# A change to a kernel

A Trainium2 kernel in Tile. Each change is traced through the code before it is run; then its result is given, and at the end why.

## The inputs

From the reference program:

~~~python
D_MODEL = 1024
BATCH = 1
SEQ = 512
DEPTH = 1
CHUNK = 64
MIX_A_WIDTH = D_MODEL // 2
MIX_B_WIDTH = D_MODEL - MIX_A_WIDTH
A_GROUPS = 8
A_GROUP_DIM = MIX_A_WIDTH // A_GROUPS
A_BLOCK = 128
B_HEADS = 8
B_HEAD_DIM = MIX_B_WIDTH // B_HEADS
B_LEFT_CHUNKS = 8
B_BAND = (B_LEFT_CHUNKS + 1) * CHUNK
REL_CLIP = 128
PEER_HEADS = 8
PEER_NKEYS = 128
PEER_EXPERTS = PEER_NKEYS * PEER_NKEYS
PEER_QDIM = 256
PEER_HALF = PEER_QDIM // 2
PEER_TOPK = 16
PEER_TOKEN_BLOCK = 128
IN_COLS = 2 * MIX_A_WIDTH + 3 * MIX_B_WIDTH
EPS = 1e-6
NEG_INF = -1e30
kernel_name = "hybrid_gmlp_chunkattn_peer_block"
_drawn_inputs = setup_inputs
def setup_inputs(seed: int = 0) -> dict:
    key = jax.random.key(seed)
    ks = jax.random.split(key, 16)
    f32 = jnp.float32
    nrm = lambda k, shape, sc: jax.random.normal(k, shape, f32) * sc
    return {
        "x": nrm(ks[0], (BATCH, SEQ, D_MODEL), 1.0),
        "ln_mix_g": 1.0 + nrm(ks[1], (DEPTH, D_MODEL), 0.02),
        "w_in": nrm(ks[2], (DEPTH, D_MODEL, IN_COLS), D_MODEL ** -0.5),
        "gmlp_norm_g": 1.0 + nrm(ks[3], (DEPTH, MIX_A_WIDTH), 0.02),
        "gmlp_w_s": nrm(ks[4], (DEPTH, A_GROUPS, A_BLOCK, A_BLOCK), A_BLOCK ** -0.5),
        "gmlp_b_s": 1.0 + nrm(ks[5], (DEPTH, A_GROUPS, A_BLOCK), 0.1),
        "q_norm_g": 1.0 + nrm(ks[6], (DEPTH, B_HEAD_DIM), 0.02),
        "k_norm_g": 1.0 + nrm(ks[7], (DEPTH, B_HEAD_DIM), 0.02),
        "rel_bias": nrm(ks[8], (DEPTH, B_HEADS, 2 * REL_CLIP + 1), 0.1),
        "w_out": nrm(ks[9], (DEPTH, D_MODEL, D_MODEL), D_MODEL ** -0.5),
        "ln_ffn_g": 1.0 + nrm(ks[10], (DEPTH, D_MODEL), 0.02),
        "peer_w_query": nrm(ks[11], (DEPTH, D_MODEL, PEER_HEADS * PEER_QDIM), D_MODEL ** -0.5),
        "peer_sub_keys": nrm(ks[12], (DEPTH, PEER_HEADS, 2, PEER_NKEYS, PEER_HALF), PEER_HALF ** -0.5),
        "peer_u": nrm(ks[13], (DEPTH, PEER_EXPERTS, D_MODEL), D_MODEL ** -0.5),
        "peer_v": nrm(ks[14], (DEPTH, PEER_EXPERTS, D_MODEL), 0.1),
    }
def setup_inputs(seed=0):
    import zlib
    import numpy as np
    out = dict(_drawn_inputs(seed))
    spreads = {}
    factors = {'ln_mix_g': 3.742,
     'gmlp_norm_g': 23.152,
     'q_norm_g': 8.0,
     'k_norm_g': 8.0,
     'rel_bias': 23.138,
     'ln_ffn_g': 64.0,
     'gmlp_b_s': 3.573}
    for name, (base, spread) in spreads.items():
        noise = np.random.default_rng([zlib.crc32(name.encode()), seed]).standard_normal(out[name].shape)
        drawn = base * np.exp(spread * noise) if base else spread * noise
        out[name] = __import__('jax').numpy.asarray(drawn.astype(out[name].dtype))
    for name, factor in factors.items():
        out[name] = (out[name] * factor).astype(out[name].dtype)
    return out
~~~

## The kernel

This version passes the check below.

~~~python
import itertools
from contextlib import ExitStack
import concourse.bass as bass
import concourse.tile as tile
from concourse import mybir
from concourse.masks import make_identity
F32 = mybir.dt.float32
F32R = mybir.dt.float32r
BF16 = mybir.dt.bfloat16
I32 = mybir.dt.int32
U32 = mybir.dt.uint32
AF = mybir.ActivationFunctionType
ALU = mybir.AluOpType
AX = mybir.AxisListType
PSUM = bass.MemoryType.PSUM
DRAM = bass.MemoryType.DRAM
P = 128
D = 1024
S = 512
TT = S // P
KT = D // P
WA = 512
HB = 8
NH = 8
TOPK = 16
NK = 128
CH = 256
CW = 512
EPS = 1e-6
LOW = -3.0e38
NPAIR = [TOPK // (i + 1) for i in range(TOPK)]
NCAND = sum(NPAIR)
POFF = [sum(NPAIR[:i]) for i in range(TOPK)]
ROWS = [(i, NPAIR.index(n) + NPAIR.count(n)) for i, n in enumerate(NPAIR) if NPAIR.index(n) == i]
GT = 1
UX = 64
ND = TT - GT
T0 = GT * P
NDT = ND * P
NDU = NDT - UX
HS = NH * TOPK // 2
NB = 128
BC = 2
NCHK = NB // BC
ORDER = [*range(GT, TT), *range(GT)]
LAG = 3
RAW = 3
HI = 5
LO = 5
ROW = 4
ROWE = 4
LAGE = 3
BRIDGE = 8
EARLY = 3
LEAD = 2
ON_ACT = 2
AHEAD = 23
LAST = 3
SOME = 14
FILL = 1
DELAY = 6
SLACK = 4
PRIO = 400
PARTS = 4
ROUTE = 5
GB = 8
TC = 8
TG = 16
NG = NDT // TG
def bcast_rows(ap, n):
    return bass.AP(tensor=ap.tensor, offset=ap.offset, ap=[[0, P], [1, n]])
def hybrid_block(tc, x, ln1, w_in, gng, wsT, bsb, qkg, bias, w_out, ln2, wq, skT, uT, ud, vd, out):
    nc = tc.nc
    ctx = ExitStack()
    with ctx:
        const = ctx.enter_context(tc.tile_pool(name="const", bufs=1))
        wst = ctx.enter_context(tc.tile_pool(name="wst", bufs=2))
        ps_u = ctx.enter_context(tc.tile_pool(name="ps_u", bufs=2, space=PSUM))
        psa_ctx = ExitStack()
        ps_a = psa_ctx.enter_context(tc.tile_pool(name="ps_a", bufs=6, space=PSUM))
        dram = ctx.enter_context(tc.tile_pool(name="dram", bufs=1, space=DRAM))
        def pu():
            return ps_u.tile([P, 512], F32, name="pu", tag="pu")
        def pa():
            return ps_a.tile([P, 512], F32, name="pa", tag="pa")
        def big(tag, dt, bufs):
            return wst.tile([P, 1024], dt, name=tag, tag=tag, bufs=bufs)
        ident = const.tile([P, P], F32, name="ident")
        make_identity(nc, ident)
        iota_k = const.tile([P, P], F32, name="iota_k")
        nc.gpsimd.iota(iota_k, pattern=[[1, P]], base=0, channel_multiplier=0,
                       allow_small_or_imprecise_dtypes=True)
        loads = []
        def load_split(src, eng=nc.vector, **dims):
            raw = big("raw", F32, RAW)
            hi = big("hi", F32R, HI)
            lo = big("lo", F32R, LO)
            fold = (lambda v: v.rearrange("p (a b) -> p a b", **dims)) if dims else (lambda v: v)
            load = nc.sync.dma_start(fold(raw), src)
            loads[:] = [getattr(load, "ins", load)]
            nc.scalar.activation(hi, raw, AF.Copy)
            eng.tensor_tensor(lo, raw, hi.bitcast(F32), op=ALU.subtract)
            return fold(hi), fold(lo)
        def chunk_of(w, c, ch=CH, eng=nc.vector):
            n = 1024 // ch
            parts = [load_split(w[j * n * P:(j + 1) * n * P, c * ch:(c + 1) * ch]
                                .rearrange("(k p) n -> p k n", p=P), eng, b=ch) for j in range(KT // n)]
            def at(k, cols=slice(0, ch)):
                return tuple(v[:, k % n, cols] for v in parts[k // n])
            return at
        def mm3(ps, lh, rh, first, last):
            nc.tensor.matmul(ps, lh[0], rh[0], start=first, stop=False)
            nc.tensor.matmul(ps, lh[0], rh[1], start=False, stop=False)
            nc.tensor.matmul(ps, lh[1], rh[0], start=False, stop=last)
        def rms_scale(pool, ss, n, w):
            r = pool.tile([P, w], F32, name="rstd", tag=f"rstd{w}", bufs=2)
            nc.vector.tensor_scalar(r, ss, 1.0 / n, EPS, op0=ALU.mult, op1=ALU.add)
            nc.scalar.activation(r, r, AF.Sqrt)
            nc.vector.reciprocal(r, r)
            return r
        def norm_transposed(pool, tiles, gain, hi, lo, ts_=range(TT)):
            xs = {}
            for t in ts_:
                ss = pool.tile([P, 1], F32, name="ss", tag="ss", bufs=4)
                junk = pool.tile([P, D], BF16, name="junk", tag="junk", bufs=2)
                nc.scalar.activation(junk, tiles[t], AF.Square, accum_out=ss)
                r = rms_scale(pool, ss, D, 1)
                xt = pool.tile([P, D], F32, name="xs", tag="xs", bufs=4)
                nc.vector.scalar_tensor_tensor(xt, tiles[t], r, gain, op0=ALU.mult, op1=ALU.mult)
                xs[t] = xt
                for j in range(2):
                    ps = pa()
                    for k in range(4):
                        nc.tensor.transpose(ps[:, k * P:(k + 1) * P], xt[:, (4 * j + k) * P:(4 * j + k + 1) * P],
                                            ident)
                    to = (slice(None), slice(4 * j, 4 * j + 4), slice(t * P, (t + 1) * P))
                    pv = ps.rearrange("p (k t) -> p k t", t=P)
                    nc.scalar.copy(hi[to], pv)
                    nc.vector.tensor_tensor(lo[to], pv, hi[to].bitcast(F32), op=ALU.subtract)
            return xs
        x_r = x.rearrange("(t p) d -> t p d", p=P)
        out_r = out.rearrange("(t p) d -> t p d", p=P)
        xn_ctx = ExitStack()
        xn = xn_ctx.enter_context(tc.tile_pool(name="xn", bufs=1))
        xh = xn.tile([P, KT, S], F32R, name="xh", tag="xh", bufs=1)
        xl = xn.tile([P, KT, S], F32R, name="xl", tag="xl", bufs=1)
        xm_ctx = ExitStack()
        xm = xm_ctx.enter_context(tc.tile_pool(name="xm", bufs=1))
        mh = xm.tile([P, KT, S], F32R, name="mh")
        ml = xm.tile([P, KT, S], F32R, name="ml")
        pre_ctx = ExitStack()
        pre = pre_ctx.enter_context(tc.tile_pool(name="pre", bufs=1))
        qkT = pre.tile([P, 8, S], F32, name="qkT")
        v_sb = [pre.tile([P, WA], F32, name=f"v_sb{t}") for t in range(TT)]
        vn = [pre.tile([P, WA], F32, name=f"vn{t}") for t in range(TT)]
        ugT = pre.tile([P, 4, S], F32, name="ugT")
        def token_major(lh, ll, w, evac, by_tile=False):
            if by_tile:
                for t in by_tile:
                    ps = pu()
                    tok = slice(t * P, (t + 1) * P)
                    for k in range(KT):
                        mm3(ps, (lh[:, k, tok], ll[:, k, tok]), w(k), k == 0, k == KT - 1)
                    evac(t, ps)
                return
            pss = [pa() if t < 3 else pu() for t in range(TT)]
            for k in range(KT):
                for t in range(TT):
                    tok = slice(t * P, (t + 1) * P)
                    mm3(pss[t], (lh[:, k, tok], ll[:, k, tok]), w(k), k == 0, k == KT - 1)
            for t in range(TT):
                evac(t, pss[t])
        with tc.tile_pool(name="prea", bufs=1) as prea:
            warm = prea.tile([P, 1], F32, name="warm")
            nc.vector.memset(warm, 1.0)
            nc.scalar.activation(warm, warm, AF.Sqrt)
            g1 = prea.tile([P, D], F32, name="g1")
            x_t = []
            for t in range(TT):
                xt = prea.tile([P, D], F32, name="x_t", tag="xq", bufs=4)
                if t == 0:
                    nc.sync.dma_start(xt[:, 0:512], x_r[t][:, 0:512])
                    nc.scalar.dma_start(xt[:, 512:D], x_r[t][:, 512:D])
                    nc.sync.dma_start(g1, bcast_rows(ln1, D))
                else:
                    nc.sync.dma_start(xt, x_r[t])
                x_t.append(xt)
                if t == 0:
                    w0 = chunk_of(w_in, 2 * WA // CW, CW)
            qkgt = const.tile([P, 2], F32, name="qkgt")
            nc.sync.dma_start(qkgt, qkg)
            nc.vector.tensor_scalar(qkgt[:, 0:1], qkgt[:, 0:1], 0.125, None, op0=ALU.mult)
            norm_transposed(prea, x_t, g1, xh, xl)
            qk = [prea.tile([P, D], F32, name="qk", tag="xq", bufs=4) for t in range(TT)]
            token_major(xh, xl, w0, lambda t, ps: nc.scalar.copy(qk[t][:, 0:CW], ps), range(TT))
            token_major(xh, xl, chunk_of(w_in, 2 * WA // CW + 1, CW),
                        lambda t, ps: nc.scalar.copy(qk[t][:, CW:2 * CW], ps))
            wv = chunk_of(w_in, 4 * WA // CW, CW)
            for t in range(TT):
                sq = prea.tile([P, D], F32, name="sq", tag="xs", bufs=4)
                nc.scalar.activation(sq, qk[t], AF.Square)
                ss = prea.tile([P, 16], F32, name="ssh", tag="ssh", bufs=2)
                nc.vector.reduce_sum(ss, sq.rearrange("p (h d) -> p h d", d=64), axis=AX.X)
                r = rms_scale(prea, ss, 64, 16)
                qn = prea.tile([P, D], F32, name="qn", tag="xs", bufs=4)
                nc.vector.tensor_tensor(qn.rearrange("p (h d) -> p h d", d=64),
                                        qk[t].rearrange("p (h d) -> p h d", d=64),
                                        r[:, :, None].to_broadcast([P, 16, 64]), op=ALU.mult)
                ps = pu()
                tok = slice(t * P, (t + 1) * P)
                for k in range(KT):
                    mm3(ps, (xh[:, k, tok], xl[:, k, tok]), wv(k), k == 0, k == KT - 1)
                nc.scalar.copy(v_sb[t], ps)
                for half in range(2):
                    ps = pa()
                    for j in range(4):
                        nc.tensor.transpose(ps[:, j * P:(j + 1) * P],
                                            qn[:, (4 * half + j) * P:(4 * half + j + 1) * P], ident)
                    nc.scalar.activation(qkT[:, 4 * half:4 * half + 4, t * P:(t + 1) * P],
                                         ps.rearrange("p (j t) -> p j t", t=P), AF.Copy,
                                         scale=qkgt[:, half:half + 1])
        with tc.tile_pool(name="preb", bufs=1) as preb:
            wst_t = preb.tile([P, 8, P], F32, name="wst_t")
            nc.sync.dma_start(wst_t, wsT)
            nc.gpsimd.memset(wst_t[64:128, :, 0:64], 0.0)
            bst = preb.tile([P, 4, P], F32, name="bst")
            nc.sync.dma_start(bst, bsb)
            gngt = preb.tile([P, WA], F32, name="gngt")
            nc.gpsimd.dma_start(gngt, bcast_rows(gng, WA))
            def rows_of(h):
                return slice((h % 2) * 64, (h % 2) * 64 + 64)
            bts, sts, pes, pTs, pvs = [], {}, {}, {}, {}
            for h in range(HB):
                bt = preb.tile([P, S], F32, name=f"bt{h}")
                nc.sync.dma_start(bt, bias[h])
                nc.gpsimd.memset(bt[0:64, 448:512], -1.0e30)
                bts.append(bt)
            def scores(t, hs):
                if hs[0] == 0:
                    sts[t] = preb.tile([P, 2, HB], F32, name="st", tag="st", bufs=2)
                nk = (t + 1) * P
                pss = []
                for h in hs:
                    rows = rows_of(h)
                    ps = pa()
                    nc.tensor.matmul(ps[:, :nk], qkT[rows, h // 2, t * P:(t + 1) * P],
                                     qkT[rows, 4 + h // 2, :nk], start=True, stop=True)
                    pss.append(ps)
                for h, ps in zip(hs, pss):
                    weights(t, h, ps)
            def weights(t, h, ps):
                st = sts[t]
                nk = (t + 1) * P
                sc = preb.tile([P, S], F32, name="sc", tag="sc", bufs=2)
                nc.vector.tensor_tensor_reduce(sc[:, :nk], ps[:, :nk], bts[h][:, S - nk:], -1.0, -LOW,
                                               op0=ALU.add, op1=ALU.min, accum_out=st[:, 0, h:h + 1])
                pe = preb.tile([P, S], F32, name="pe", tag="pe", bufs=2 * LAG + 1)
                nc.scalar.activation(pe[:, :nk], sc[:, :nk], AF.Exp, scale=-1.0, bias=st[:, 0, h:h + 1],
                                     accum_out=st[:, 1, h:h + 1])
                nc.vector.reciprocal(st[:, 1, h:h + 1], st[:, 1, h:h + 1])
                nc.vector.tensor_scalar(pe[:, :nk], pe[:, :nk], st[:, 1, h:h + 1], None, op0=ALU.mult)
                pes[t, h] = pe
            def transposed(t, h):
                pe = pes.pop((t, h))
                nk = (t + 1) * P
                pt = pu()
                for j in range(t + 1):
                    nc.tensor.transpose(pt[:, j * P:(j + 1) * P], pe[:, j * P:(j + 1) * P], ident)
                pT = preb.tile([P, S], F32, name="pT", tag="pT", bufs=3)
                nc.scalar.copy(pT[:, :nk], pt[:, :nk])
                pTs[t, h] = pT
            def values(t, hs):
                if hs[0] == 0:
                    pvs[t] = pa()
                pv = pvs[t]
                pair = slice(hs[0] // 2 * P, (hs[0] // 2 + 1) * P)
                pTh = [pTs.pop((t, h)) for h in hs]
                for j in range(t + 1):
                    for h, pT in zip(hs, pTh):
                        nc.tensor.matmul(pv[rows_of(h), pair], v_sb[j][:, h * 64:(h + 1) * 64],
                                         pT[:, j * P:(j + 1) * P], start=j == 0, stop=j == t)
            def mixed(t):
                to = (slice(None), slice(4, 8), slice(t * P, (t + 1) * P))
                pv = pvs.pop(t).rearrange("p (k t) -> p k t", t=P)
                nc.scalar.copy(mh[to], pv)
                nc.vector.tensor_tensor(ml[to], pv, mh[to].bitcast(F32), op=ALU.subtract)
            def gate_values():
                token_major(xh, xl, chunk_of(w_in, WA // CW, CW),
                            lambda t, ps: nc.vector.tensor_copy(vn[t], ps))
                for t in range(TT):
                    nc.scalar.activation(vn[t], vn[t], AF.Gelu_apprx_tanh)
                for t in range(TT):
                    ss = preb.tile([P, 1], F32, name="ss", tag="ss", bufs=4)
                    junk = preb.tile([P, WA], BF16, name="junk", tag="junk", bufs=2)
                    nc.scalar.activation(junk, vn[t], AF.Square, accum_out=ss)
                    r = rms_scale(preb, ss, WA, 1)
                    nc.vector.scalar_tensor_tensor(vn[t], vn[t], r, gngt, op0=ALU.mult, op1=ALU.mult)
            def gated():
                for c in range(2):
                    w = chunk_of(w_in, c)
                    for m in range(2):
                        ps = pa()
                        for k in range(KT):
                            mm3(ps, w(k, slice(m * P, (m + 1) * P)), (xh[:, k, :], xl[:, k, :]),
                                k == 0, k == KT - 1)
                            if k % 4 == 3:
                                if k == KT - 1:
                                    nc.vector.tensor_copy(ugT[:, 2 * c + m, :], ps)
                                yield
            def spatial():
                for t in range(TT):
                    ps = pa()
                    for g in range(8):
                        nc.tensor.matmul(ps[(g % 2) * 64:(g % 2) * 64 + 64, (g // 2) * P:(g // 2 + 1) * P],
                                         vn[t][:, g * 64:(g + 1) * 64], wst_t[:, g, :], start=True, stop=True)
                    nc.vector.tensor_tensor(vn[t].rearrange("p (g i) -> p g i", i=P),
                                            ps.rearrange("p (g i) -> p g i", i=P), bst, op=ALU.add)
                    yield
            def gated_values():
                nc.scalar.activation(ugT, ugT, AF.Gelu_apprx_tanh)
                for t in range(TT):
                    tok = slice(t * P, (t + 1) * P)
                    a = vn[t].rearrange("p (g i) -> p g i", i=P)
                    nc.vector.tensor_tensor(a, a, ugT[:, :, tok], op=ALU.mult)
                    nc.scalar.activation(mh[:, 0:4, tok], a, AF.Copy)
                    nc.vector.tensor_tensor(ml[:, 0:4, tok], a, mh[:, 0:4, tok].bitcast(F32), op=ALU.subtract)
            gate_values()
            fill = itertools.chain(gated(), spatial())
            steps = [(t, (h, h + 1)) for t in range(TT) for h in range(0, HB, 2)]
            with tc.manual_schedule(engines={mybir.EngineType.PE}):
                for i in range(len(steps) + LAG + 3):
                    if i < len(steps):
                        scores(*steps[i])
                    next(fill, None)
                    if i == len(steps) - 1:
                        gated_values()
                    if 0 <= i - LAG < len(steps):
                        t, hs = steps[i - LAG]
                        for h in hs:
                            transposed(t, h)
                    if 0 <= i - LAG - 1 < len(steps):
                        t, hs = steps[i - LAG - 1]
                        values(t, hs)
                    if 0 <= i - LAG - 2 < len(steps) and steps[i - LAG - 2][1][1] == HB - 1:
                        mixed(steps[i - LAG - 2][0])
                for _ in fill:
                    pass
        pre_ctx.close()
        xbp = ctx.enter_context(tc.tile_pool(name="xbp", bufs=1, side="right"))
        xch = xbp.tile([P, KT, NDU], F32R, name="xch")
        xcl = xbp.tile([P, KT, NDU], F32R, name="xcl")
        xbh = xn.tile([P, KT, S], F32R, name="xbh", tag="xh", bufs=1)
        xbl = xn.tile([P, KT, S], F32R, name="xbl", tag="xl", bufs=1)
        x2d = dram.tile([TT, P, D], F32, name="x2d")
        xbd = dram.tile([2, P, D], F32, name="xbd")
        with tc.tile_pool(name="prec", bufs=1) as preb:
            g2row = preb.tile([P, D], F32, name="g2row")
            nc.gpsimd.dma_start(g2row, bcast_rows(ln2, D))
            x2 = []
            for t in range(TT):
                xt = preb.tile([P, D], F32, name="x2", tag="x2", bufs=TT)
                nc.sync.dma_start(xt, x_r[t])
                x2.append(xt)
            def residual(c):
                cs = slice(c * CW, (c + 1) * CW)
                return lambda t, ps: nc.vector.tensor_tensor(x2[t][:, cs], x2[t][:, cs], ps, op=ALU.add)
            token_major(mh, ml, chunk_of(w_out, 0, CW), residual(0))
            token_major(mh, ml, chunk_of(w_out, 1, CW), residual(1), ORDER)
            for t in ORDER:
                nc.sync.dma_start(x2d[t], x2[t])
            with tc.high_priority(offset=PRIO):
                xs = norm_transposed(preb, x2, g2row, xbh, xbl, ORDER)
            nc.sync.dma_start(xbd[0], xs[0])
            nc.sync.dma_start(xbd[1], xs[TT - 1])
        xm_ctx.close()
        psa_ctx.close()
        ps_x = ctx.enter_context(tc.tile_pool(name="ps_x", bufs=1, space=PSUM))
        ps_a = ctx.enter_context(tc.tile_pool(name="ps_b", bufs=4, space=PSUM))
        def px():
            return ps_x.tile([P, D], F32, name="px", tag="px")
        rt = ctx.enter_context(tc.tile_pool(name="rt", bufs=1, side="right"))
        eidx = rt.tile([P, TT, NH * TOPK], F32, name="eidx")
        gate = rt.tile([P, TT, NH * TOPK], F32, name="gate")
        eint = rt.tile([P, NH * TOPK], I32, name="eint")
        hw = rt.tile([P, NH * TOPK], F32, name="hw")
        actp = ctx.enter_context(tc.tile_pool(name="actp", bufs=1, side="right"))
        acts = {}
        gat_ctx = ExitStack()
        gat = gat_ctx.enter_context(tc.tile_pool(name="gat", bufs=1, side="right"))
        xbu = px()
        row = gat.tile([P, D], F32, name="rowe", tag="rowe", bufs=ROWE)
        for i in range(P // UX):
            nc.sync.dma_start(row[i * UX:(i + 1) * UX, :], xbd[1, P - UX:, :])
        nc.scalar.copy(xbu[:, 0:512], row[:, 0:512])
        nc.scalar.copy(xbu[:, 512:], row[:, 512:])
        eu = gat.tile([P, HS], F32, name="eu")
        eui = gat.tile([P, HS], I32, name="eui")
        du = gat.tile([P, HS], F32, name="du")
        dots = gat.tile([P, NH // 2, 2, TOPK], F32, name="dots")
        early, issued = [], []
        def gather_early(n):
            for j in early[:n]:
                row = gat.tile([P, D], F32, name="rowe", tag="rowe", bufs=ROWE)
                nc.gpsimd.indirect_dma_start(out=row, out_offset=None, in_=ud,
                                             in_offset=bass.IndirectOffsetOnAxis(ap=eui[:, j:j + 1], axis=0))
                issued.append((j, row))
            del early[:n]
        def dots_early(lag):
            while len(issued) > lag:
                j, row = issued.pop(0)
                nc.vector.scalar_tensor_tensor(row, row, 1.0, xbu, op0=ALU.mult, op1=ALU.mult,
                                               accum_out=du[:, j:j + 1])
        def indices_early(h):
            js = slice(h // 2 * TOPK, (h // 2 + 1) * TOPK)
            nc.gpsimd.dma_start(eu[0:P - UX, js], eidx[P - UX:P, TT - 1, (h + 1) * TOPK:(h + 2) * TOPK])
            nc.scalar.copy(eu[P - UX:P, js], eidx[P - UX:P, TT - 1, h * TOPK:(h + 1) * TOPK])
        def ready_early(h):
            js = slice(h // 2 * TOPK, (h // 2 + 1) * TOPK)
            nc.scalar.copy(eui[:, js], eu[:, js])
            early.extend(range(js.start, js.stop))
        def weights_early(part):
            own = slice(P - UX, P)
            d = du.rearrange("p (a k) -> p a k", k=TOPK)
            if part == 0:
                nc.vector.tensor_copy(dots[own, :, 0, :], d[own])
                nc.gpsimd.dma_start(dots[own, :, 1, :], d[0:P - UX])
            else:
                nc.scalar.activation(dots[own], dots[own], AF.Gelu_apprx_tanh)
                nc.vector.tensor_tensor(gate[own, TT - 1, :], gate[own, TT - 1, :],
                                        dots[own].rearrange("p a b k -> p (a b k)"), op=ALU.mult)
        ready, begun, more = [], [], []
        def split_tile(i, eng):
            c, b = divmod(i, BC)
            if b == 0:
                slot = c % (AHEAD + 1)
                acts[c] = (actp if slot < SOME else more[0]).tile([P, BC, NDU], F32, name="act", tag=f"act{slot}")
            ready.append((c, b, load_split(uT[i], eng, b=P)))
        def multiply_tile(whole=False):
            c, b, (hi, lo) = ready.pop(0)
            ps = pu()
            for k in range(KT):
                x2 = (xbh[:, k, T0:T0 + NDU], xbl[:, k, T0:T0 + NDU]) if whole else (xch[:, k, :], xcl[:, k, :])
                mm3(ps[:, :NDU], (hi[:, k, :], lo[:, k, :]), x2, k == 0, k == KT - 1)
            begun.append((c, b, ps))
        def activate_tile():
            c, b, ps = begun.pop(0)
            nc.scalar.activation(acts[c][:, b, :], ps[:, :NDU], AF.Gelu_apprx_tanh)
        def first_products(i, n, eng=nc.vector, whole=False):
            for j in range(i, i + n):
                split_tile(j, eng)
                multiply_tile(whole)
                activate_tile()
                yield
        bits = rt.tile([P, 6], U32, name="bits")
        for i in range(6):
            nc.vector.memset(bits[:, i:i + 1], 1 << i)
        routing = ExitStack()
        rq = routing.enter_context(tc.tile_pool(name="rq", bufs=1))
        s0d = dram.tile([NH, P, 2 * NK], F32, name="s0d")
        def top16(val, pos, src, scratch):
            nc.vector.max(val[:, 0:8], src)
            nc.vector.max_index(pos[:, 0:8], val[:, 0:8], src)
            nc.vector.match_replace(scratch, val[:, 0:8], src, LOW)
            nc.vector.max(val[:, 8:16], scratch)
            nc.vector.max_index(pos[:, 8:16], val[:, 8:16], scratch)
        def keys(pool, n):
            return (pool.tile([P, 2, n, 2, TOPK], F32, name="top", tag="top", bufs=2),
                    pool.tile([P, n, 2, TOPK], U32, name="pos", tag="pos", bufs=2))
        def best_keys(pool, top, pos, u, p2, src):
            rep = pool.tile([P, NK], F32, name="rep", tag="rep", bufs=2)
            top16(top[:, 0, u, p2, :], pos[:, u, p2, :], src, rep)
        def pairs(pool, top, pos, n):
            nc.scalar.activation(top[:, 1, :, 0, :], pos[:, :, 0, :], AF.Copy, scale=float(NK))
            nc.scalar.copy(top[:, 1, :, 1, :], pos[:, :, 1, :])
            cand = pool.tile([P, 2, n, NCAND], F32, name="cand", tag="cand", bufs=2)
            a = top.rearrange("p a t q r -> p (a t) q r")
            c = cand.rearrange("p a t n -> p (a t) n")
            for i, j in ROWS:
                m, w = j - i, NPAIR[i]
                full = [P, 2 * n, m, w]
                nc.vector.tensor_tensor(c[:, :, POFF[i]:POFF[i] + m * w].rearrange("p c (m n) -> p c m n", n=w),
                                        a[:, :, 1, None, 0:w].to_broadcast(full),
                                        a[:, :, 0, i:j, None].to_broadcast(full), op=ALU.add)
            return cand
        def choose(pool, cand, n, best, to, mask, tree):
            nc.gpsimd.tensor_copy(tree, cand[:, 1, :, None, 0:32].to_broadcast([P, n, TOPK, 32]))
            bpos = pool.tile([P, n, TOPK], U32, name="bpos", tag="bpos", bufs=2)
            for t in range(n):
                rep = pool.tile([P, NCAND], F32, name="rep2", tag="rep2", bufs=2)
                top16(best[:, t, :], bpos[:, t, :], cand[:, 0, t, :], rep)
            nc.vector.tensor_tensor(mask.rearrange("p (l n) -> p l n", l=6),
                                    bpos.rearrange("p t k -> p (t k)")[:, None, :]
                                    .to_broadcast([P, 6, n * TOPK]),
                                    bits[:, :, None].to_broadcast([P, 6, n * TOPK]), op=ALU.bitwise_and)
            mask = mask.rearrange("p (l t k) -> p l t k", t=n, k=TOPK)
            for i in reversed(range(6)):
                if i == 5:
                    m = NCAND - 32
                    other = cand[:, 1, :, None, 32:NCAND].to_broadcast([P, n, TOPK, m])
                else:
                    m = 1 << i
                    other = tree[:, :, :, m:2 * m]
                nc.vector.copy_predicated(tree[:, :, :, 0:m],
                                          mask[:, i, :, :, None].to_broadcast([P, n, TOPK, m]), other)
            nc.vector.tensor_copy(to, tree[:, :, :, 0])
        def softmax(pool, best, n):
            full = [P, n, TOPK]
            ex = pool.tile(full, F32, name="ex")
            nc.vector.tensor_tensor(ex, best, best[:, :, 0:1].to_broadcast(full), op=ALU.subtract)
            nc.scalar.activation(ex, ex, AF.Exp)
            zs = pool.tile([P, n], F32, name="zs")
            nc.vector.reduce_sum(zs, ex, axis=AX.X)
            nc.vector.reciprocal(zs, zs)
            nc.vector.tensor_tensor(best, ex, zs[:, :, None].to_broadcast(full), op=ALU.mult)
        def candidates(h):
            w = chunk_of(wq, h, eng=nc.gpsimd)
            skt = rq.tile([P, 2, NK], F32, name="skt", tag="skt", bufs=2)
            nc.sync.dma_start(skt, skT[:, 2 * h:2 * h + 2, :])
            top, pos = keys(rq, ND)
            qts = []
            for p2 in range(2):
                ps = pa()
                for k in range(KT):
                    mm3(ps, w(k, slice(p2 * P, (p2 + 1) * P)), (xbh[:, k, :], xbl[:, k, :]),
                        k == 0, k == KT - 1)
                qt = rq.tile([P, S], F32, name="qt", tag="qt", bufs=2)
                nc.scalar.copy(qt, ps)
                qts.append(qt)
            fill = first_products((len(acts)) * BC, FILL * BC, nc.gpsimd, True)
            next(fill, None)
            s0 = rq.tile([P, 2, NK], F32, name="s0", tag="s0", bufs=2)
            for p2 in range(2):
                sp = pa()
                for t in range(TT):
                    nc.tensor.matmul(sp[:, t * P:(t + 1) * P], qts[p2][:, t * P:(t + 1) * P],
                                     skt[:, p2, :], start=True, stop=True)
                sc = rq.tile([P, ND, NK], F32, name="scr", tag="scr", bufs=2)
                nc.scalar.copy(sc, sp.rearrange("p (t n) -> p t n", n=NK)[:, GT:, :])
                nc.scalar.copy(s0[:, p2, :], sp[:, 0:NK])
                for t in range(ND):
                    best_keys(rq, top, pos, t, p2, sc[:, t, :])
            nc.scalar.dma_start(s0d[h], s0.rearrange("p a n -> p (a n)"))
            for _ in fill:
                pass
            return pairs(rq, top, pos, ND)
        for _ in first_products(0, BC, nc.vector, True):
            pass
        cands = []
        for h in range(NH + 1):
            if h > 2 and h % 2 == 1:
                ready_early(h - 3)
            dots_early(0)
            gather_early(EARLY)
            if h < NH:
                cands.append(candidates(h))
            else:
                for _ in first_products(len(acts) * BC, BRIDGE, nc.gpsimd, True):
                    pass
            if h > 0:
                hs = slice((h - 1) * TOPK, h * TOPK)
                mask = pa()[:, 0:6 * ND * TOPK].bitcast(U32)
                tree = rq.tile([P, ND, TOPK, 32], F32, name="tree", tag="tree", bufs=1)
                choose(rq, cands.pop(0), ND, gate[:, GT:, hs], eidx[:, GT:, hs], mask, tree)
                if h % 2 == 0:
                    indices_early(h - 2)
            if h == 4:
                nc.gpsimd.tensor_copy(xch, xbh[:, :, T0:T0 + NDU])
                nc.gpsimd.tensor_copy(xcl, xbl[:, :, T0:T0 + NDU])
        softmax(rq, gate[:, GT:, :].rearrange("p t (h k) -> p (t h) k", k=TOPK), ND * NH)
        ready_early(NH - 2)
        routing.close()
        xn_ctx.close()
        gd = dram.tile([NB // GB, P, NG, GB * TG], F32, name="gd")
        more.append(ctx.enter_context(tc.tile_pool(name="more", bufs=1)))
        gp_ctx = ExitStack()
        gp = gp_ctx.enter_context(tc.tile_pool(name="gp", bufs=1))
        def indices_of(t):
            ei = gp.tile([P, NH * TOPK], I32, name="ei", tag="ei", bufs=1)
            ii = gp.tile([P, 2, NH * TOPK], I32, name="ii", tag="ii", bufs=1)
            ff = gp.tile([P, 2, NH * TOPK], F32, name="ff", tag="ff", bufs=2)
            nc.scalar.copy(ei, eidx[:, t, :])
            nc.vector.tensor_scalar(ii[:, 0, :], ei, 7, None, op0=ALU.logical_shift_right)
            nc.vector.tensor_scalar(ii[:, 1, :], ei, NK - 1, None, op0=ALU.bitwise_and)
            nc.scalar.copy(ff, ii)
            return ff
        def gates_of(t, ff):
            ps = pa()
            nc.tensor.transpose(ps[:, 0:P], ff[:, 0, :], ident)
            nc.tensor.transpose(ps[:, P:2 * P], ff[:, 1, :], ident)
            nc.tensor.transpose(ps[:, 2 * P:3 * P], gate[:, t, :], ident)
            it = ps[:, 0:2 * P].rearrange("p (a t) -> p a t", a=2)
            gt = gp.tile([P, P], F32, name="gt", tag="gt", bufs=2)
            nc.scalar.copy(gt, ps[:, 2 * P:3 * P])
            ni = gp.tile([P, P], F32, name="ni", tag="ni", bufs=2)
            nc.scalar.activation(ni, ps[:, 0:P], AF.Copy, scale=-1.0)
            return it, ni, gt
        def second_one_hot(g, c):
            it, ni, gt = g
            ts_ = slice(c * TC, (c + 1) * TC)
            full = [P, TC, P]
            bm = gp.tile([P, TC, P], F32, name="bm", tag="bm", bufs=LEAD + 1)
            nc.vector.tensor_tensor(bm, iota_k[:, None, :].to_broadcast(full),
                                    it[:, 1, ts_, None].to_broadcast(full), op=ALU.is_equal)
            nc.gpsimd.tensor_tensor(bm, bm, gt[:, ts_, None].to_broadcast(full), op=ALU.mult)
            return bm
        def first_one_hot(g, c):
            it, ni, gt = g
            ts_ = slice(c * TC, (c + 1) * TC - ON_ACT)
            full = [P, TC - ON_ACT, P]
            am = gp.tile([P, TC, P], F32, name="am", tag="am", bufs=LEAD + 1)
            nc.vector.tensor_tensor(am[:, 0:TC - ON_ACT, :], iota_k[:, None, :].to_broadcast(full),
                                    it[:, 0, ts_, None].to_broadcast(full), op=ALU.is_equal)
            for i in range(TC - ON_ACT, TC):
                nc.scalar.activation(am[:, i, :], iota_k, AF.Abs, bias=ni[:, c * TC + i:c * TC + i + 1])
            rest = am[:, TC - ON_ACT:, :]
            nc.scalar.activation(rest, rest, AF.Relu, scale=-1.0, bias=1.0)
            return am
        def products(am, bm, c, st):
            for q in range(TC // 4):
                ps = pa()
                for i in range(4):
                    nc.tensor.matmul(ps[:, i * P:(i + 1) * P], am[:, 4 * q + i, :], bm[:, 4 * q + i, :],
                                     start=True, stop=True)
                t0 = (c * TC + 4 * q) % TG
                nc.scalar.copy(st[:, :, t0:t0 + 4], ps.rearrange("p (t b) -> p b t", b=NB))
        def store(n, st):
            nc.scalar.dma_start(gd[:, :, n, :].rearrange("q p f -> p q f"),
                                st.rearrange("p (q b) t -> p q (b t)", b=GB))
        def rows_of_v(c):
            return [load_split(vd.rearrange("(a b) d -> a b d", b=NB)[:, c * BC + b, :]) for b in range(BC)]
        steps = NDT // TC
        per = P // TC
        weights, bms, ams, gs, ff = {}, {}, {}, {}, {}
        i0 = len(acts) * BC
        split = i0
        def split_next(eng=nc.gpsimd):
            nonlocal split
            if split < AHEAD * BC:
                split_tile(split, eng)
                split += 1
        engines = {getattr(mybir.EngineType, e) for e in ("PE", "DVE", "Activation", "Pool")}
        own = steps - UX // TC
        with tc.manual_schedule(engines=engines):
            ff[0] = indices_of(GT)
            split_next()
            gs[0] = gates_of(GT, ff.pop(0))
            split_next()
            for n in range(steps + LEAD):
                t, c = divmod(n, per)
                if n < steps:
                    bms[n] = second_one_hot(gs[t], c)
                if n >= LEAD:
                    m = n - LEAD
                    if m * TC % TG == 0:
                        st = gp.tile([P, NB, TG], F32, name="gst", tag="gst", bufs=2)
                    products(ams.pop(m), bms.pop(m), m % per, st)
                    if (m + 1) * TC % TG == 0:
                        store(m * TC // TG, st)
                while begun:
                    activate_tile()
                if n < steps:
                    ams[n] = first_one_hot(gs[t], c)
                if n < own - 7:
                    gather_early(n % 2 + 1 if len(early) > own - 7 - n else 1)
                dots_early(LAGE)
                if t + 1 < ND:
                    if c == per - 5:
                        ff[t + 1] = indices_of(GT + t + 1)
                    if c == per - 2:
                        gs[t + 1] = gates_of(GT + t + 1, ff[t + 1])
                if n == own - 7:
                    assert not early
                    dots_early(0)
                    weights_early(0)
                if n == own - 5:
                    weights_early(1)
                if n == own - 1:
                    gs[t] = gates_of(GT + t, ff.pop(t))
                here = LEAD + (AHEAD * BC - i0 - LAST * BC - LEAD) * (n + 1) // steps
                while split - len(ready) - i0 < min(here, AHEAD * BC - i0 - LAST * BC):
                    multiply_tile()
                    split_next(nc.vector if split % 2 else nc.gpsimd)
            while ready:
                if split == AHEAD * BC and not weights:
                    weights[0] = rows_of_v(0)
                multiply_tile()
                split_next(nc.vector)
                if len(begun) > 1:
                    activate_tile()
            while begun:
                activate_tile()
        gp_ctx.close()
        gat_ctx.close()
        ep = ctx.enter_context(tc.tile_pool(name="ep", bufs=1))
        xb0 = ep.tile([P, D], F32, name="xb0")
        nc.gpsimd.dma_start(xb0, xbd[0])
        acc0 = ep.tile([P, D], F32, name="acc0")
        nc.gpsimd.dma_start(acc0, x2d[0])
        def route_gathered(b):
            n = NH // PARTS
            sc = ep.tile([P, n, 2, NK], F32, name="sc0", tag="sc0", bufs=1)
            (nc.sync if b else nc.gpsimd).dma_start(sc.rearrange("p h a n -> p h (a n)"), s0d[b * n:(b + 1) * n].rearrange("h p a -> p h a"))
            top, pos = keys(ep, n)
            for h in range(n):
                for p2 in range(2):
                    best_keys(ep, top, pos, h, p2, sc[:, h, p2, :])
            hs = slice(b * n * TOPK, (b + 1) * n * TOPK)
            best, to = (x[:, 0, hs].rearrange("p (h k) -> p h k", k=TOPK) for x in (gate, eidx))
            mask = ep.tile([P, 6 * n * TOPK], U32, name="mask", tag="mask", bufs=1)
            tree = ep.tile([P, D], F32, name="tree", tag="row", bufs=ROW)
            choose(ep, pairs(ep, top, pos, n), n, best, to, mask,
                   tree.rearrange("p (h k m) -> p h k m", h=n, k=TOPK))
            softmax(ep, best, n)
            nc.vector.tensor_copy(eint[:, hs], eidx[:, 0, hs])
        def gather_u(j):
            row = ep.tile([P, D], F32, name="row", tag="row", bufs=ROW)
            nc.gpsimd.indirect_dma_start(out=row, out_offset=None, in_=ud,
                                         in_offset=bass.IndirectOffsetOnAxis(ap=eint[:, j:j + 1], axis=0))
            nc.vector.scalar_tensor_tensor(row, row, 1.0, xb0, op0=ALU.mult, op1=ALU.mult,
                                           accum_out=hw[:, j:j + 1])
            if j % TOPK == TOPK - 1:
                hs = slice(j + 1 - TOPK, j + 1)
                nc.scalar.activation(hw[:, hs], hw[:, hs], AF.Gelu_apprx_tanh)
                nc.vector.tensor_tensor(hw[:, hs], hw[:, hs], gate[:, 0, hs], op=ALU.mult)
        def gather_v(j):
            row = ep.tile([P, D], F32, name="row", tag="row", bufs=ROW)
            nc.gpsimd.indirect_dma_start(out=row, out_offset=None, in_=vd,
                                         in_offset=bass.IndirectOffsetOnAxis(ap=eint[:, j:j + 1], axis=0))
            nc.vector.scalar_tensor_tensor(acc0, row, hw[:, j:j + 1], acc0, op0=ALU.mult, op1=ALU.add)
        gathers = []
        for h in range(NH + 1):
            for j in range(TOPK):
                if h < NH:
                    gathers.append((gather_u, h * TOPK + j))
                if h > 0:
                    gathers.append((gather_v, (h - 1) * TOPK + j))
        def gather_some(n):
            for _ in range(min(n, len(gathers))):
                f, j = gathers.pop(0)
                f(j)
        acx = px()
        accs = [[acx[:, 0:512], acx[:, 512:]]] + [[pa() for _ in range(2)] for _ in range(ND - 1)]
        gcs = {}
        def load_gates(q, eng):
            gcs[q] = ep.tile([P, NG, GB, TG], F32, name="gc", tag="gc", bufs=2)
            eng.dma_start(gcs[q].rearrange("p n b t -> p (n b t)"), gd[q].rearrange("p n f -> p (n f)"))
        def second_product(c):
            w = weights.pop(c) if c in weights else rows_of_v(c)
            if c == 0:
                load_gates(0, nc.gpsimd)
            gc = gcs[c * BC // GB]
            act = acts.pop(c)
            wh = ep.tile([P, BC, NDT], F32R, name="wh", tag="wh", bufs=2)
            wl = ep.tile([P, BC, NDT], F32R, name="wl", tag="wl", bufs=2)
            for b in range(BC):
                bb = (c * BC + b) % GB
                av = act[:, b, :].rearrange("p (n t) -> p n t", t=TG)
                nc.vector.tensor_tensor(av, av, gc[:, 0:NDU // TG, bb, :], op=ALU.mult)
            nc.scalar.activation(wh[:, :, 0:NDU], act, AF.Copy)
            mark = nc.vector.tensor_tensor(wl[:, :, 0:NDU], act, wh[:, :, 0:NDU].bitcast(F32), op=ALU.subtract)
            if c * BC % GB == BC and c * BC + GB < NB:
                with tc.issue_after(loads[-1]):
                    load_gates(c * BC // GB + 1, nc.sync)
            b0 = (c * BC) % GB
            gu = gc[:, NDU // TG:, b0:b0 + BC, :]
            hu, lu = (w_[:, :, NDU:].rearrange("p b (n t) -> p n b t", t=TG) for w_ in (wh, wl))
            nc.scalar.activation(hu, gu, AF.Copy)
            nc.vector.tensor_tensor(lu, gu, hu.bitcast(F32), op=ALU.subtract)
            order = [(b, t) for b in range(BC) for t in range(ND)]
            if c == NCHK - 1:
                order.sort(key=lambda bt: bt[1])
            for b, t in order:
                first = c == 0 and b == 0
                last = c == NCHK - 1 and b == BC - 1
                tok = slice(t * P, (t + 1) * P)
                for half in range(2):
                    ds_ = slice(half * 512, (half + 1) * 512)
                    nc.tensor.matmul(accs[t][half], wh[:, b, tok], w[b][0][:, ds_], start=first, stop=False)
                    nc.tensor.matmul(accs[t][half], wh[:, b, tok], w[b][1][:, ds_], start=False, stop=False)
                for half in range(2):
                    ds_ = slice(half * 512, (half + 1) * 512)
                    nc.tensor.matmul(accs[t][half], wl[:, b, tok], w[b][0][:, ds_], start=False, stop=last)
            return mark
        total = len(gathers)
        weight = 2 * NCHK - AHEAD
        with tc.manual_schedule(engines={mybir.EngineType.PE}):
            for c in range(NCHK):
                with tc.high_priority(offset=PRIO):
                    mark = second_product(c)
                    if c + AHEAD < NCHK:
                        for b in range(BC):
                            eng = nc.gpsimd if c < PARTS * ROUTE and b == 0 else nc.vector
                            for _ in first_products((c + AHEAD) * BC + b, 1, eng):
                                pass
                if c % ROUTE == 0 and c < PARTS * ROUTE:
                    route_gathered(c // ROUTE)
                passed = c + 1 + min(c + 1, NCHK - AHEAD)
                with tc.issue_after(mark.ins if hasattr(mark, "ins") else mark):
                    gather_some(min(total, total * max(0, passed - DELAY) // (weight - SLACK - DELAY))
                                - (total - len(gathers)))
            gather_some(len(gathers))
        nc.sync.dma_start(out_r[0], acc0)
        for t in range(ND):
            res = ep.tile([P, D], F32, name="res", tag="row", bufs=ROW)
            nc.sync.dma_start(res, x2d[GT + t])
            for half in range(2):
                ds_ = slice(half * 512, (half + 1) * 512)
                nc.vector.tensor_tensor(res[:, ds_], res[:, ds_], accs[t][half], op=ALU.add)
            nc.sync.dma_start(out_r[GT + t], res)
def layouts(inputs):
    import numpy as np
    f = {k: np.asarray(v) for k, v in inputs.items()}
    diff = np.arange(P)[:, None] + 384 - np.arange(S)[None, :]
    rel = np.clip(diff, -128, 128) + 128
    a = {
        "x": f["x"][0],
        "ln1": f["ln_mix_g"][0],
        "w_in": f["w_in"][0],
        "gng": f["gmlp_norm_g"][0],
        "wsT": f["gmlp_w_s"][0].transpose(2, 0, 1),
        "bsb": np.broadcast_to(f["gmlp_b_s"][0].reshape(4, 2, 1, P), (4, 2, 64, P)).transpose(1, 2, 0, 3)
        .reshape(P, 4, P),
        "qkg": np.stack([np.tile(f["q_norm_g"][0], 2), np.tile(f["k_norm_g"][0], 2)], axis=1),
        "bias": f["rel_bias"][0][:, rel],
        "w_out": f["w_out"][0],
        "ln2": f["ln_ffn_g"][0],
        "wq": f["peer_w_query"][0],
        "skT": f["peer_sub_keys"][0].transpose(3, 0, 1, 2).reshape(P, 2 * NH, NK),
        "uT": f["peer_u"][0].reshape(P, NB, KT, P).transpose(1, 3, 2, 0).reshape(NB, P, KT * P),
        "ud": f["peer_u"][0],
        "vd": f["peer_v"][0],
    }
    return {k: np.ascontiguousarray(v) for k, v in a.items()}
def kernel(**inputs):
    import concourse.bacc as bacc
    from concourse.bass_utils import run_bass_kernel_spmd
    nc = bacc.Bacc("TRN2", target_bir_lowering=False, num_devices=1)
    arrays, args = {}, []
    for name, a in layouts(inputs).items():
        arrays[f"in_{name}"] = a
        args.append(nc.dram_tensor(f"in_{name}", a.shape, mybir.dt.from_np(a.dtype), kind="ExternalInput").ap())
    args.append(nc.dram_tensor("out_0", (S, D), F32, kind="ExternalOutput").ap())
    with tile.TileContext(nc) as tc:
        hybrid_block(tc, *args)
    r = run_bass_kernel_spmd(nc, [arrays], core_ids=[0])
    return r.results[0]["out_0"].reshape(1, S, D)
~~~

## The check

Each version is built for the chip and then run in the instruction-level simulator with its race detector on. The run must end, and the outputs must be finite and agree with the reference within bounds. A version can fail by a data race, a semaphore race, a deadlock, NaN or inf, wrong values, a read of memory that it has not written, or a refusal by the build. The simulator fills memory that was never written with NaN and refuses most reads of bytes that still belong to an earlier tile. Tile gives a tile its slot at its first write; tiles of one tag take their slots in the order in which the code first writes them, while other ready work may be reordered; a deadlock over slots is found when the kernel is built. The race detector takes semaphore waits and drains, with what follows from them, as order. Queue order serves between TensorE's matmuls and transposes, except in the row-tile case below; on another engine it does not order a compute instruction's write after an earlier compute instruction's read, whatever the distance. It also counts as data races, when nothing orders them, two engines on one PSUM bank and 32-partition quadrant, reads included; two matmuls from different row tiles of one tiling mode into one bank and quadrant; and two Pool instructions in which different Q7 cores both read or both write the same 16 partitions, the cores being counted from each operand's start partition. A wait on an engine's compute instruction covers its earlier compute instructions. Most reads of SBUF or PSUM bytes last written under another tensor's name are refused, padding included.

## Change 1, to the kernel above

~~~diff
--- before.py
+++ after.py
@@ -48,10 +48,11 @@
 HI = 5
 LO = 5
 ROW = 4
+ROWA = 8
 ROWE = 4
 LAGE = 3
 BRIDGE = 8
-EARLY = 3
+EARLY = 6
 LEAD = 2
 ON_ACT = 2
 AHEAD = 23
@@ -62,7 +63,7 @@
 SLACK = 4
 PRIO = 400
 PARTS = 4
-ROUTE = 5
+ROUTE = 6
 GB = 8
 TC = 8
 TG = 16
@@ -388,7 +389,9 @@
         gat_ctx = ExitStack()
         gat = gat_ctx.enter_context(tc.tile_pool(name="gat", bufs=1, side="right"))
         xbu = px()
-        row = gat.tile([P, D], F32, name="rowe", tag="rowe", bufs=ROWE)
+        routing = ExitStack()
+        rq = routing.enter_context(tc.tile_pool(name="rq", bufs=1))
+        row = rq.tile([P, D], F32, name="rowe", tag="rowe", bufs=ROWA)
         for i in range(P // UX):
             nc.sync.dma_start(row[i * UX:(i + 1) * UX, :], xbd[1, P - UX:, :])
         nc.scalar.copy(xbu[:, 0:512], row[:, 0:512])
@@ -398,9 +401,9 @@
         du = gat.tile([P, HS], F32, name="du")
         dots = gat.tile([P, NH // 2, 2, TOPK], F32, name="dots")
         early, issued = [], []
-        def gather_early(n):
+        def gather_early(n, rows_of, n_rows):
             for j in early[:n]:
-                row = gat.tile([P, D], F32, name="rowe", tag="rowe", bufs=ROWE)
+                row = rows_of.tile([P, D], F32, name="rowe", tag="rowe", bufs=n_rows)
                 nc.gpsimd.indirect_dma_start(out=row, out_offset=None, in_=ud,
                                              in_offset=bass.IndirectOffsetOnAxis(ap=eui[:, j:j + 1], axis=0))
                 issued.append((j, row))
@@ -454,8 +457,6 @@
         bits = rt.tile([P, 6], U32, name="bits")
         for i in range(6):
             nc.vector.memset(bits[:, i:i + 1], 1 << i)
-        routing = ExitStack()
-        rq = routing.enter_context(tc.tile_pool(name="rq", bufs=1))
         s0d = dram.tile([NH, P, 2 * NK], F32, name="s0d")
         def top16(val, pos, src, scratch):
             nc.vector.max(val[:, 0:8], src)
@@ -550,7 +551,7 @@
             if h > 2 and h % 2 == 1:
                 ready_early(h - 3)
             dots_early(0)
-            gather_early(EARLY)
+            gather_early(EARLY, rq, ROWA)
             if h < NH:
                 cands.append(candidates(h))
             else:
@@ -661,7 +662,7 @@
                 if n < steps:
                     ams[n] = first_one_hot(gs[t], c)
                 if n < own - 7:
-                    gather_early(n % 2 + 1 if len(early) > own - 7 - n else 1)
+                    gather_early(1, gp, ROWE)
                 dots_early(LAGE)
                 if t + 1 < ND:
                     if c == per - 5:
@@ -758,9 +759,11 @@
                 nc.vector.tensor_tensor(av, av, gc[:, 0:NDU // TG, bb, :], op=ALU.mult)
             nc.scalar.activation(wh[:, :, 0:NDU], act, AF.Copy)
             mark = nc.vector.tensor_tensor(wl[:, :, 0:NDU], act, wh[:, :, 0:NDU].bitcast(F32), op=ALU.subtract)
-            if c * BC % GB == BC and c * BC + GB < NB:
+            if c == 1:
                 with tc.issue_after(loads[-1]):
-                    load_gates(c * BC // GB + 1, nc.sync)
+                    load_gates(1, nc.sync)
+            elif c * BC % GB == 0 and 0 < c * BC < NB - GB:
+                load_gates(c * BC // GB + 1, nc.sync)
             b0 = (c * BC) % GB
             gu = gc[:, NDU // TG:, b0:b0 + BC, :]
             hu, lu = (w_[:, :, NDU:].rearrange("p b (n t) -> p n b t", t=TG) for w_ in (wh, wl))
@@ -788,10 +791,8 @@
                 with tc.high_priority(offset=PRIO):
                     mark = second_product(c)
                     if c + AHEAD < NCHK:
-                        for b in range(BC):
-                            eng = nc.gpsimd if c < PARTS * ROUTE and b == 0 else nc.vector
-                            for _ in first_products((c + AHEAD) * BC + b, 1, eng):
-                                pass
+                        for _ in first_products((c + AHEAD) * BC, BC):
+                            pass
                 if c % ROUTE == 0 and c < PARTS * ROUTE:
                     route_gathered(c // ROUTE)
                 passed = c + 1 + min(c + 1, NCHK - AHEAD)
~~~

### Trace

1. The diff, in order.
 - Constants: `ROWA = 8` is new, `EARLY` goes from 3 to 6, `ROUTE` from 5 to 6.
 - `routing` and `rq` (left side) are opened earlier, before the first `rowe` tile. That tile moves from `gat` (4 slots) to `rq` (8 slots), and the old opening lines go.
 - `gather_early` takes a pool and a slot count. The routing loop passes `rq, ROWA`; the one-hot loop passes `gp, ROWE` and gathers one row a step.
 - `second_product`: gate loads for q of 2 and up move from c%4==1 to c%4==0, without `issue_after`.
 - The main loop: all `first_products` splits go to the Vector engine.

2. Is the index count still drained before `assert not early`? `ready_early` adds 16 at h=3, 5, 7 and after the loop. Gathers of 6 run at h=3 to 8: lists 16→10, 10→4, 20→14, 14→8, 24→18, 18→12. Then 12+16 = 28 remain. In the one-hot loop `steps` = 384/8 = 48 and `own` = 40, so `n < own - 7` gives 33 trips of one. 28 ≤ 33, so the assertion holds.

3. Does `rq` still fit during routing? In bytes per partition: const 1056, wst 13×4096 = 53248, xn 32768, xbp 20480, rt 5152, actp 14×2560 = 35840, gat 1280. For rq: rows 32768, skt 2048, top 1536, pos 768, rep 1024, qt 4096, s0 2048, scr 3072, cand 2432, bpos 384, rep2 448, tree 6144, ex 1536, zs 96, together 58400. The total is 208224. The Trainium skill's SBUF page gives about 208 KiB usable, 212992 bytes, so about 4.6 KiB is left. In the one-hot loop gat loses 16 KiB and gp gains 16 KiB, so that sum does not change.

4. Are eight slots enough inside routing? Each h runs `dots_early(0)` before `gather_early(EARLY, rq, ROWA)`, so at most 6 rows are live against 8 slots. The first `row`, copied into `xbu`, is allocation 0 and its readers are the two `nc.scalar.copy` lines. No shortage there.

5. Who consumes the rows gathered at h=8? The order in the code is: at h=8, `dots_early(0)`, then `gather_early(EARLY, rq, ROWA)`, which appends six entries to `issued`. After that come `first_products`, `choose`, `indices_early`, `softmax`, `ready_early(NH - 2)` and then `routing.close()`. No `dots_early` stands between that gather and the close. So six rows of the pool `rq` are unread when the pool ends. In the earlier version the rows lived in `gat`, which closes only after the one-hot loop. The next reader is `dots_early(LAGE)` in the one-hot loop: at n=0 `issued` holds 6+1 = 7 entries, so four are popped, all rows of `rq`. Trips n=1 and n=2 pop the other two.

6. Is the space of those rows taken by something earlier than those reads? After `routing.close()` and `xn_ctx.close()` the left side falls back to xn's base. `more` takes the slots 14 to 23, 10×2560 = 25600 bytes; `gp` follows. With tags laid in first-use order: ei 512, ii 1024, ff 2048, gt 1024, ni 1024, so bm starts at 31232 and covers 31232 to 43520. xn held 32768 bytes, so the rows of `rq`, its first tag, lie at 32768 to 65536. Even with another order, gp's roughly 62 KB spans from 25600 to about 87000 and rq spans 32768 to about 91000, so nearly all of the two pools coincide.

7. Which slots hold the pending rows? Allocation 0 is the xbu row; h=3 to 7 make allocations 1 to 30; h=8 makes 31 to 36, that is, if the slots are taken in turn, slots 7, 0, 1, 2, 3, 4. Slot 0 is 32768 to 36864. The first bm slot is 31232 to 35328, which overlaps slot 0.

8. What orders the two? A tile's release depends on all of its accessors, so the release of slot 0 of `rq` waits for the `scalar_tensor_tensor` in `dots_early`, a Vector instruction. The first write of bm is `nc.vector.tensor_tensor(bm, ...)` in `second_one_hot(gs[t], c)`, at n=0, also on the Vector engine, and the loop stands under `tc.manual_schedule(engines=engines)` with DVE among the engines, so that queue keeps code order. `second_one_hot` at n=0 comes before `dots_early(LAGE)` at n=0. Thus bm needs the row's space released, the release needs the dot, and the dot stands behind bm in the same in-order queue. Neither can go first. Could another engine's order free it? The dot has only the one Vector instruction as reader, so no.

9. If instead the release took only the accessors before the close, bm would overwrite slot 0 before the dot reads it, and the dot would read bytes last written under another tensor's name. Both readings end in a failure; the first is what release on all accessors gives.

10. The gate loads: c=0 loads 0, c=1 loads 1, c=4 loads 2, and so on to c=56 (112 < 120), which loads 15. All sixteen are loaded. At c=4 the slot of q=0 was last read at c=3, so its release is ahead of the new load. That closes.

11. Does `ROUTE = 6` leave routing ahead of the gathers? Parts are routed at c = 0, 6, 12, 18. Up to c=5 the count is 256·6//95 = 16, while part 1's first gather has position 48. At c=11 the count is 48 against 112; at c=17 it is 80 against 176. `eint` is written before use.

12. Moving the splits to the Vector engine is a legal `tensor_tensor` on SBUF, with the same tiles and operands.

13. Weighing: counts, gate loads, route timing and space close. The six h=8 rows outlive `rq`, and their last readers queue behind writes that need their bytes. That is met on every schedule. The forecast is a slot deadlock found at the build, with a read of foreign bytes as the lesser possibility.

Verdict before the run: it deadlocks (chance of passing: 7 in 100).

### Result

The version deadlocked.

~~~text
DeadlockException: Deadlock detected!
Tile raw_4483 (needed by I-4486, InstDMACopy from kernel.py::100) is waiting for a slot of tag 'raw' (without tag= or offset=, a tile's tag is its name) of pool 'wst' (bufs=3); all of that tag's slots are held by raw_4390, raw_4404, raw_4452.
If the tiles on a line above must be live at the same time, raise bufs= for their tag or give some of them another tag.
  line 844, in kernel: with tile.TileContext(nc) as tc:
~~~

## Trying a fix

Steps 5 and 8 found the fault: six rows of `rq` stay unread at `routing.close()`. The message's `raw_4483` is likely downstream: the three `wst` slots, held by `raw_4390`, `raw_4404` and `raw_4452`, wait on stalled manual queues. A repair must read those rows before the close.

~~~diff
--- before.py
+++ after.py
@@ -570,4 +570,5 @@
         softmax(rq, gate[:, GT:, :].rearrange("p t (h k) -> p (t h) k", k=TOPK), ND * NH)
         ready_early(NH - 2)
+        dots_early(0)
         routing.close()
         xn_ctx.close()
~~~

All six dots now precede the manual block, so the space of `rq` can be released before `gp` needs it. `du` gets the same columns. In the one-hot loop at most three rows remain after a trip, and the next makes four, matching `ROWE`. The 28 remaining gathers still fit 33 trips, and no bytes are added. The remaining risk is a fault in the later gate loads or routing that the deadlock hid; their counts close. Chance of passing: 88 in 100.

The patched version passed the check.

The run confirms that the drain removes the deadlock and that the forecast's counts close; the patched version was not run on a chip. It does not show which blocked instruction kept the `raw` slots, which the try marks as likely. The patch cures the fault. It gives up the overlap of the six dots with the one-hot loop. The try's "must read those rows before the close" is too strong: the h=8 rows could instead lie in `gat`, which outlives that loop. That needs room, since six rows are 24576 bytes and step 3 leaves about 4.6 KiB. No such version was run.

## Why change 1 failed

The deciding rule is that a tile's space is released only after all its accessors, so no reader may be ordered behind a write that needs that space. It comes from Tile's release rule and from the queue order fixed by `tc.manual_schedule`. Before the change the rows lived in `gat`, closed only after the one-hot loop, and that protected them.

On a chip. The build stops while the instructions are being ordered, so no program exists and nothing reaches a chip.

The trace in hindsight. The forecast was right, and steps 5 and 8 decided it. The trace did not foresee that the message would blame `raw` of `wst`, a likely consequence. The exact overlap in steps 6 and 7 rested on a guessed tag layout, which no message confirms. The subtotal and total of step 3 recount: 149824 outside `rq` and 58400 in it give 208224. The patched version passed with step 2's 28 gathers left for 33 trips.

To carry over. When a tile moves into a pool that closes earlier, check that no reader of its last allocations is ordered behind a write that needs their space. Issuing every reader before the close is one way to ensure it. The check matters most when the readers sit in a deferred list and the next block fixes the engines' order.
